# A change to a kernel

A Trainium2 kernel in Tile. Each change is traced through the code before it is run; then its result is given, and at the end why.

## The inputs

From the reference program:

~~~python
D_MODEL = 1024
BATCH = 1
SEQ = 256
DEPTH = 2
MEM_LEN = 256
CHUNK = 64
Q_BLOCK = 128
ROPE_THETA = 10000.0
EPS = 1e-6
NEG_BIG = -1e30
DIFF_HEADS = 8
DIFF_HD = 64
DIFF_VD = 2 * DIFF_HD
DIFF_W = DIFF_HEADS * DIFF_VD
LRU_W = D_MODEL
LRU_BLOCKS = 8
LRU_BW = LRU_W // LRU_BLOCKS
CONV_W = 4
RG_C = 8.0
XATTN_HEADS = 4
XATTN_HD = D_MODEL // XATTN_HEADS
XATTN_W = XATTN_HEADS * XATTN_HD
N_BRANCH = 3
D_FF = 4 * D_MODEL
IN_SPLITS = (
    2 * DIFF_HEADS * DIFF_HD,
    2 * DIFF_HEADS * DIFF_HD,
    DIFF_W,
    LRU_W,
    LRU_W,
    XATTN_W,
    N_BRANCH * D_MODEL,
)
N_IN = sum(IN_SPLITS)
kernel_name = 'hybrid_diffattn_rglru_memxattn_gated'
_drawn_inputs = setup_inputs
def setup_inputs(seed: int = 0) -> dict:
    key = jax.random.key(seed)
    ks = iter(jax.random.split(key, 40))
    f32 = jnp.float32
    def nrm(shape, scale):
        return jax.random.normal(next(ks), shape, f32) * scale
    def gain(shape):
        return 1.0 + 0.05 * jax.random.normal(next(ks), shape, f32)
    x = jax.random.normal(next(ks), (BATCH, SEQ, D_MODEL), f32)
    mem = jax.random.normal(next(ks), (BATCH, MEM_LEN, D_MODEL), f32)
    u = jax.random.uniform(next(ks), (DEPTH, LRU_W), f32, minval=0.9, maxval=0.999)
    a0 = u ** (1.0 / RG_C)
    rg_lambda = jnp.log(a0) - jnp.log1p(-a0)
    return {
        'x': x,
        'mem': mem,
        'norm_mix_pre': gain((DEPTH, D_MODEL)),
        'norm_mix_post': gain((DEPTH, D_MODEL)),
        'norm_mlp_pre': gain((DEPTH, D_MODEL)),
        'norm_mlp_post': gain((DEPTH, D_MODEL)),
        'norm_mem': gain((DEPTH, D_MODEL)),
        'w_in': nrm((DEPTH, D_MODEL, N_IN), D_MODEL ** -0.5),
        'b_gate': nrm((DEPTH, N_BRANCH, D_MODEL), 0.1),
        'lambda_q1': nrm((DEPTH, DIFF_HD), 0.1),
        'lambda_k1': nrm((DEPTH, DIFF_HD), 0.1),
        'lambda_q2': nrm((DEPTH, DIFF_HD), 0.1),
        'lambda_k2': nrm((DEPTH, DIFF_HD), 0.1),
        'diff_subln': gain((DEPTH, DIFF_VD)),
        'conv_w': nrm((DEPTH, CONV_W, LRU_W), CONV_W ** -0.5),
        'conv_b': nrm((DEPTH, LRU_W), 0.02),
        'rg_wa': nrm((DEPTH, LRU_BLOCKS, LRU_BW, LRU_BW), LRU_BW ** -0.5),
        'rg_ba': nrm((DEPTH, LRU_W), 0.1),
        'rg_wi': nrm((DEPTH, LRU_BLOCKS, LRU_BW, LRU_BW), LRU_BW ** -0.5),
        'rg_bi': nrm((DEPTH, LRU_W), 0.1),
        'rg_lambda': rg_lambda,
        'w_kv_mem': nrm((DEPTH, D_MODEL, 2 * XATTN_W), D_MODEL ** -0.5),
        'w_proj_attn': nrm((DEPTH, DIFF_W, D_MODEL), DIFF_W ** -0.5),
        'w_proj_lru': nrm((DEPTH, LRU_W, D_MODEL), LRU_W ** -0.5),
        'w_proj_mem': nrm((DEPTH, XATTN_W, D_MODEL), XATTN_W ** -0.5),
        'w_out': nrm((DEPTH, D_MODEL, D_MODEL), D_MODEL ** -0.5),
        'w_mlp_up': nrm((DEPTH, D_MODEL, D_FF), D_MODEL ** -0.5),
        'w_mlp_down': nrm((DEPTH, D_FF, D_MODEL), D_FF ** -0.5),
    }
def setup_inputs(seed=0):
    import zlib
    import numpy as np
    out = dict(_drawn_inputs(seed))
    spreads = {}
    factors = {'norm_mem': 6.607,
     'lambda_k1': 13.75,
     'rg_ba': 28.264,
     'rg_bi': 13.903,
     'diff_subln': 5.463,
     'conv_b': 4.204,
     'lambda_q2': 8.0,
     'lambda_k2': 8.0,
     'rg_wa': 2.879}
    for name, (base, spread) in spreads.items():
        noise = np.random.default_rng([zlib.crc32(name.encode()), seed]).standard_normal(out[name].shape)
        drawn = base * np.exp(spread * noise) if base else spread * noise
        out[name] = __import__('jax').numpy.asarray(drawn.astype(out[name].dtype))
    for name, factor in factors.items():
        out[name] = (out[name] * factor).astype(out[name].dtype)
    return out
~~~

## The kernel

This version passes the check below. Lines that stand in the diff are not repeated here, as marked.

~~~python
import math
from contextlib import ExitStack
import concourse.bass as bass
import concourse.tile as tile
from concourse import mybir
from concourse._compat import with_exitstack
from concourse.masks import make_identity
F32 = mybir.dt.float32
F32R = mybir.dt.float32r
I32 = mybir.dt.int32
AF = mybir.ActivationFunctionType
ALU = mybir.AluOpType
AX = mybir.AxisListType
DEPTH = 2
D = 1024
S = 256
HEADS = 8
XH = 4
EPS = 1e-6
NEG_BIG = -1e30
# ... lines 21 to 34 stand in the diff
        for j in range(4):
            out += [("g%d" % b, j), (pj, j)]
    out += [("wo", j) for j in range(4)]
    return out
def kv_plan(l):
    return [("mk", j) for j in range(4)] + [("mv", j) for j in range(4)]
def full_plan():
    out = []
    for l in range(DEPTH):
        out += [(l,) + c for c in layer_plan(l)]
        if l + 1 < DEPTH:
            out += [(l + 1,) + c for c in kv_plan(l + 1)[:4]]
        out += [(l, "up", j) for j in range(16)]
        out += [(l, "dn", j) for j in range(16)]
        if l + 1 < DEPTH:
            out += [(l + 1,) + c for c in kv_plan(l + 1)[4:]]
    return out
@with_exitstack
def trunk(ctx, tc, x_in, mem_in, w_in, par_in, lamv_in, post_in, rope_in, out):
    nc = tc.nc
# ... lines 55 to 62 stand in the diff
    ps_sc = ctx.enter_context(tc.tile_pool(name="pssc", bufs=1, space=bass.MemoryType.PSUM))
    ps_at = ctx.enter_context(tc.tile_pool(name="psat", bufs=2, space=bass.MemoryType.PSUM))
    def a8(name, dt=F32):
        return p_a8.tile([128, 2048], dt, tag="a8", name=name)
    def f8(t):
        return t.rearrange("p (k n) -> p k n", k=8)
    def tmp(name, dt=F32):
        return p_tmp.tile([128, 512], dt, tag="tmp", name=name)
    def sm(name, n):
        return p_sm.tile([128, n], F32, tag="sm_" + name, name=name)
    def sc():
        return ps_sc.tile([128, 1024], F32, tag="sc", name="sc")
    def acc():
        return ps_acc.tile([128, 512], F32, tag="acc", name="acc")
    def at():
# ... lines 78 to 90 stand in the diff
        t = a8("mem%d" % l)
        for i in range(2):
            nc.sync.dma_start(out=t[:, i * 1024:(i + 1) * 1024], in_=mem_in[i * 128:(i + 1) * 128, :])
        mem_t[l] = t
    load_mem(0)
    xt = const.tile([128, 2, 1024], F32, name="xt")
    for i in range(2):
        nc.sync.dma_start(out=xt[:, i, :], in_=x_in[i * 128:(i + 1) * 128, :])
    plan = full_plan()
    state = {"dma": 0, "split": 0, "use": 0}
    raw_t, hl_t = {}, {}
    def issue_dma(i):
        if plan[i][1] == "rg":
            t = a8("rgw")
        else:
# ... lines 106 to 143 stand in the diff
            dve.tensor_tensor(lo, src, hi.bitcast(F32), op=ALU.subtract)
# ... lines 145 to 169 stand in the diff
        a = sm("na", n)
        dve.tensor_scalar(v, ss, mul, EPS, op0=ALU.mult, op1=ALU.add)
        dve.tensor_scalar(y.bitcast(I32), v.bitcast(I32), 1, None, op0=ALU.logical_shift_right)
        dve.tensor_scalar(y.bitcast(I32), y.bitcast(I32), -1, 0x5F3759DF, op0=ALU.mult, op1=ALU.add)
        for _ in range(3):
            dve.tensor_tensor(a, y, y, op=ALU.mult)
# ... lines 176 to 226 stand in the diff
        dve.tensor_scalar(nba, par[:, :, P_BA, :], -1.0, None, op0=ALU.mult)
        dve.tensor_scalar(hbi, par[:, :, P_BI, :], 0.5, None, op0=ALU.mult)
        dve.tensor_scalar(hbg, par[:, :, P_BG:P_BG + 3, :], 0.5, None, op0=ALU.mult)
        lm = par[:, :, P_LAM, :]
        e = sm("spe", npar).rearrange("p (l k) -> p l k", l=DEPTH)
        s = sm("sps", npar).rearrange("p (l k) -> p l k", l=DEPTH)
        q = sm("spq", npar).rearrange("p (l k) -> p l k", l=DEPTH)
        o = sm("spo", npar).rearrange("p (l k) -> p l k", l=DEPTH)
        act.activation(out=e, in_=lm, func=AF.Abs)
        act.activation(out=e, in_=e, func=AF.Exp, scale=-1.0)
        dve.tensor_scalar(s, e, 2.0, None, op0=ALU.add)
        dve.reciprocal(s, s)
        dve.tensor_tensor(s, s, e, op=ALU.mult)
        dve.tensor_tensor(q, s, s, op=ALU.mult)
        dve.tensor_scalar(o, q, 1.0 / 13, 1.0 / 11, op0=ALU.mult, op1=ALU.add)
        for d in (9, 7, 5, 3, 1):
            dve.tensor_tensor(o, o, q, op=ALU.mult)
            dve.tensor_scalar(o, o, 1.0 / d, None, op0=ALU.add)
        dve.tensor_tensor(o, o, s, op=ALU.mult)
# ... lines 246 to 252 stand in the diff
        act.activation(out=sv, in_=sv, func=AF.Exp)
        for l in range(DEPTH):
            li = 0.8 - 0.6 * math.exp(-0.3 * l)
            dve.tensor_tensor(lam[:, l:l + 1], sv[:, 2 * l:2 * l + 1], sv[:, 2 * l + 1:2 * l + 2], op=ALU.subtract)
# ... lines 257 to 273 stand in the diff
        mh, ml = mhat.pop(l)
# ... lines 275 to 286 stand in the diff
        kh, kl = (f8(t) for t in kmem.pop(l))
        vh, vl = (t.rearrange("p (t n) -> p t n", t=2) for t in vmem.pop(l))
        yh, yl = ym
        for h in range(XH):
            ps = at()
            for t in range(2):
                o = ps[:, t * 256:(t + 1) * 256]
                ts = slice(t * 128, (t + 1) * 128)
                n = 0
                for k in (2 * h, 2 * h + 1):
                    for a, b in ((qh, kh), (qh, kl), (ql, kh)):
                        pe.matmul(o, a[:, k, ts], b[:, k, :], start=(n == 0), stop=(n == 5))
                        n += 1
            nm = sm("xnm", 2)
            dve.tensor_reduce(nm, ps.rearrange("p (t n) -> p t n", t=2), axis=AX.X, op=ALU.max, negate=True)
            e = tmp("xe")
            s = sm("xs", 2)
            for t in range(2):
                act.activation(out=e[:, t * 256:(t + 1) * 256], in_=ps[:, t * 256:(t + 1) * 256], func=AF.Exp,
                               bias=nm[:, t:t + 1], accum_out=s[:, t:t + 1])
            r = sm("xr", 2)
            dve.reciprocal(r, s)
            for t in range(2):
                dve.tensor_scalar(e[:, t * 256:(t + 1) * 256], e[:, t * 256:(t + 1) * 256], r[:, t:t + 1], None,
                                  op0=ALU.mult)
            yield
            pt = at()
            for m in range(2):
                for t in range(2):
                    pe.transpose(pt[:, m * 256 + t * 128:m * 256 + (t + 1) * 128],
                                 e[:, t * 256 + m * 128:t * 256 + (m + 1) * 128], ident)
            ph, pl = tmp("xph", F32R), tmp("xpl", F32R)
            split_to(ph, pl, pt)
            yield
            po = at()
            for i in range(2):
                o = po[:, i * 256:(i + 1) * 256]
                fs = slice((2 * h + i) * 128, (2 * h + i + 1) * 128)
                n = 0
                for m in range(2):
                    ms = slice(m * 256, (m + 1) * 256)
                    for a, b in ((vh, ph), (vh, pl), (vl, ph)):
                        pe.matmul(o, a[:, m, fs], b[:, ms], start=(n == 0), stop=(n == 5))
                        n += 1
            sl = slice(h * 512, (h + 1) * 512)
            split_to(yh[:, sl], yl[:, sl], po)
            yield
    def conv(l, j, ps, xc):
        for i in range(2):
            f = 2 * j + i
            o = f8(xc)[:, f, :]
            z = ps[:, i * 256:(i + 1) * 256]
            cw = [par[:, l, P_CONV + c, f:f + 1] for c in range(4)]
            act.activation(out=o, in_=z, func=AF.Identity, scale=cw[3], bias=par[:, l, P_CB, f:f + 1])
            for c in (2, 1, 0):
                d = 3 - c
# ... lines 343 to 351 stand in the diff
        wv = rgw.rearrange("p (c n d) -> p c n d", c=2, n=8)
        xv = f8(xc)
        ev, av, tv = a8("lE"), a8("lA"), a8("lT")
        for j in range(4):
            sl = slice(j * 512, (j + 1) * 512)
            e, a, ti, xs = ev[:, sl], av[:, sl], tv[:, sl], xc[:, sl]
            pr = at()
            for i in range(2):
                f = 2 * j + i
                pe.matmul(pr[:, i * 256:(i + 1) * 256], wv[:, 0, f, :], xv[:, f, :], start=True, stop=True)
            for i in range(2):
# ... lines 363 to 369 stand in the diff
            for i in range(2):
                f = 2 * j + i
                pe.matmul(pi[:, i * 256:(i + 1) * 256], wv[:, 1, f, :], xv[:, f, :], start=True, stop=True)
            for i in range(2):
# ... lines 374 to 386 stand in the diff
        yield
        for j in range(4):
            sl = slice(j * 512, (j + 1) * 512)
            dve.tensor_tensor(tv[:, sl], tv[:, sl], ev[:, sl], op=ALU.mult)
        dve.memset(f8(av)[:, :, 0:1], 0.0)
        yield
        dve.tensor_tensor_scan(xc, av, tv, 0.0, op0=ALU.mult, op1=ALU.add)
        yield
        yh, yl = yl_
        for j in range(4):
            sl = slice(j * 512, (j + 1) * 512)
            dve.scalar_tensor_tensor(xc[:, sl], xc[:, sl], 0.5, g2[:, sl], op0=ALU.mult, op1=ALU.mult)
            split_to(yh[:, sl], yl[:, sl], xc[:, sl])
            yield
    def rope_T(which, n, t, ps, dst):
        cs = rope[:, t, 2 * which, :].unsqueeze(1).to_broadcast([128, 8, 64])
        sn = rope[:, t, 2 * which + 1, :]
        z = ps.rearrange("p (g d) -> p g d", g=8)
        m1, m2 = tmp("rp1"), tmp("rp2")
        v1, v2 = (m.rearrange("p (g d) -> p g d", g=8) for m in (m1, m2))
        dve.tensor_tensor(v1, z, cs, op=ALU.mult)
        dve.tensor_tensor(v2[:, :, 0:32], z[:, :, 32:64], sn[:, 0:32].unsqueeze(1).to_broadcast([128, 8, 32]), op=ALU.mult)
        dve.tensor_tensor(v2[:, :, 32:64], z[:, :, 0:32], sn[:, 32:64].unsqueeze(1).to_broadcast([128, 8, 32]), op=ALU.mult)
        dve.tensor_tensor(m1, m1, m2, op=ALU.add)
        pt = at()
        for i in range(4):
            pe.transpose(pt[:, i * 128:(i + 1) * 128], m1[:, i * 128:(i + 1) * 128], ident)
        act.copy(f8(dst)[:, 4 * n:4 * n + 4, t * 128:(t + 1) * 128], pt.rearrange("p (h t) -> p h t", h=4))
    def attn(l, qT, kT, va, ya):
        qv, kv = f8(qT), f8(kT)
        vv = va.rearrange("p (t n) -> p t n", t=2)
        yh, yl = (f8(t) for t in ya)
        for g in range(2):
            pts = []
            for h in range(4 * g, 4 * g + 4):
                pb = []
                ps = sc().rearrange("p (c n) -> p c n", c=2)
                for b in range(2):
                    nk = 128 * (b + 1)
                    sv = ps[:, :, 128 * b:128 * b + nk]
                    for c in range(2):
                        cs = slice(64 * c, 64 * c + 64)
                        pe.matmul(sv[:, c, :], qv[cs, h, b * 128:(b + 1) * 128], kv[cs, h, 0:nk],
                                  start=True, stop=True)
                    dve.memset(sv[0:64, :, nk - 64:nk], NEG_BIG)
                    nm = sm("anm", 2)
                    dve.tensor_reduce(nm, sv, axis=AX.X, op=ALU.max, negate=True)
                    e = tmp("ae")
                    ss = sm("as", 2)
                    for c in range(2):
                        act.activation(out=e[:, c * nk:(c + 1) * nk], in_=sv[:, c, :], func=AF.Exp,
                                       bias=nm[:, c:c + 1], accum_out=ss[:, c:c + 1])
                    r = sm("ar", 2)
                    dve.reciprocal(r, ss)
                    dve.tensor_scalar(e[:, nk:2 * nk], e[:, nk:2 * nk], r[:, 1:2], lam[:, l:l + 1], op0=ALU.mult,
                                      op1=ALU.mult)
                    dve.scalar_tensor_tensor(e[:, 0:nk], e[:, 0:nk], r[:, 0:1], e[:, nk:2 * nk], op0=ALU.mult,
                                             op1=ALU.subtract)
                    pb.append(e)
                    yield
                pt = at()
# ... lines 448 to 454 stand in the diff
            for b in range(2):
                po = at()
                for i in range(4):
                    h = 4 * g + i
                    o = po[:, i * 128:(i + 1) * 128]
                    hs = slice(h * 128, (h + 1) * 128)
                    for m in range(b + 1):
                        c0 = 128 * (b + m)
                        pe.matmul(o, pts[i][:, c0:c0 + 128], vv[:, m, hs], start=(m == 0), stop=(m == b))
                sq = tmp("asq")
                act.activation(out=sq, in_=po, func=AF.Square)
                ss = sm("ass", 4)
                dve.tensor_reduce(ss, sq.rearrange("p (h d) -> p h d", h=4), axis=AX.X, op=ALU.add)
                r = rsqrt(ss, 4, 1.0 / 128)
                o = tmp("ao")
                dve.tensor_tensor(o.rearrange("p (h d) -> p h d", h=4), po.rearrange("p (h d) -> p h d", h=4),
                                  r.unsqueeze(2).to_broadcast([128, 4, 128]), op=ALU.mult)
                yield
                pt = at()
                for i in range(4):
                    pe.transpose(pt[:, i * 128:(i + 1) * 128], o[:, i * 128:(i + 1) * 128], ident)
# ... lines 476 to 483 stand in the diff
    for l in range(DEPTH):
        if l > 0:
# ... lines 486 to 553 stand in the diff
                    dve.scalar_tensor_tensor(th, th, 1.0, ps, op0=ALU.add, op1=ALU.mult)
# ... lines 555 to 599 stand in the diff
    w = np.empty((len(plan), 128, 2048), np.float32)
# ... lines 601 to 607 stand in the diff
        if nm == "rg":
            for c, key in enumerate(("rg_wa", "rg_wi")):
                w[i, :, c * 1024:(c + 1) * 1024] = inp[key][l].transpose(1, 0, 2).reshape(128, 1024)
        elif nm in ("q", "k", "v"):
            w[i] = tok_chunk(inp["w_in"][l], W_IN_COLS[nm] + 512 * (j // 2), 512 * (j % 2))
        elif nm in W_IN_COLS:
            w[i] = feat_chunk(inp["w_in"][l], W_IN_COLS[nm] + 256 * j)
        elif nm == "mk":
            w[i] = feat_chunk(inp["w_kv_mem"][l], 256 * j)
        elif nm == "mv":
            w[i] = tok_chunk(inp["w_kv_mem"][l], 1024 + 512 * (j // 2), 512 * (j % 2))
        elif nm in proj:
            w[i] = feat_chunk(inp[proj[nm]][l], 256 * j)
        else:
            m = inp[tok[nm]][l]
            nk = m.shape[0] // 512
            w[i] = tok_chunk(m, 512 * (j // nk), 512 * (j % nk))
    par = np.empty((128, DEPTH * NVEC * 8 + DEPTH), np.float32)
    for l in range(DEPTH):
        vec = [inp["norm_mix_pre"][l], inp["norm_mlp_pre"][l], inp["norm_mem"][l]]
        vec += [inp["conv_w"][l, c] for c in range(4)]
        vec += [inp["conv_b"][l], inp["rg_ba"][l], inp["rg_bi"][l], inp["rg_lambda"][l]]
        vec += [inp["b_gate"][l, b] for b in range(3)]
        for v, a in enumerate(vec):
            c0 = (l * NVEC + v) * 8
            par[:, c0:c0 + 8] = a.reshape(8, 128).T
        par[:, DEPTH * NVEC * 8 + l] = inp["diff_subln"][l]
    lamv = np.stack([np.stack([inp[k][l] for k in ("lambda_q1", "lambda_q2", "lambda_k1", "lambda_k2")])
                     for l in range(DEPTH)]).astype(np.float32)
    post = np.stack([inp[k][l] for l in range(DEPTH) for k in ("norm_mix_post", "norm_mlp_post")])
    pos = np.arange(S, dtype=np.float32)
    inv = (1.0 / (np.float32(10000.0) ** (np.arange(32, dtype=np.float32) / np.float32(32)))).astype(np.float32)
    ang = (pos[:, None] * inv[None, :]).astype(np.float32)
    c, s = np.cos(ang), np.sin(ang)
    kc, ks = np.concatenate([c, c], 1), np.concatenate([-s, s], 1)
    tab = np.stack([kc * 0.125, ks * 0.125, kc, ks], 1).astype(np.float32)
    rope = np.ascontiguousarray(tab.reshape(2, 128, 4, 64).transpose(1, 0, 2, 3))
    return {
        "x": np.ascontiguousarray(inp["x"][0]),
        "mem": np.ascontiguousarray(inp["mem"][0]),
        "w": w,
        "par": par,
        "lamv": lamv,
        "post": np.ascontiguousarray(post),
        "rope": rope,
    }
def kernel(**inputs):
    import numpy as _np
    import concourse.bacc as _bacc
    import concourse.tile as _tile
    from concourse import mybir as _mybir
    from concourse.bass_utils import run_bass_kernel_spmd as _run
    arrays = pack(_np, {k: _np.asarray(v) for k, v in inputs.items()})
    nc = _bacc.Bacc("TRN2", target_bir_lowering=False, num_devices=1)
    args, feed = [], {}
    for name, a in arrays.items():
        feed["in_" + name] = a
        args.append(nc.dram_tensor("in_" + name, a.shape, _mybir.dt.from_np(a.dtype), kind="ExternalInput").ap())
    args.append(nc.dram_tensor("out_0", (S, D), F32, kind="ExternalOutput").ap())
    with _tile.TileContext(nc) as tc:
        trunk(tc, *args)
    r = _run(nc, [feed], core_ids=[0])
    return r.results[0]["out_0"].reshape(1, S, D)
~~~

## The check

Each version is built for the chip and then run in the instruction-level simulator with its race detector on. The run must end, and the outputs must be finite and agree with the reference within bounds. A version can fail by a data race, a semaphore race, a deadlock, NaN or inf, wrong values, a read of memory that it has not written, or a refusal by the build. The simulator fills memory that was never written with NaN and refuses most reads of bytes that still belong to an earlier tile. Tile gives a tile its slot at its first write; tiles of one tag take their slots in the order in which the code first writes them, while other ready work may be reordered; a deadlock over slots is found when the kernel is built.

## Change 1, to the kernel above

~~~diff
--- before.py
+++ after.py
@@ -21,14 +21,15 @@
 RG_C = 8.0
 P_MIX, P_MLP, P_MEM, P_CONV, P_CB, P_BA, P_BI, P_LAM, P_BG = 0, 1, 2, 3, 7, 8, 9, 10, 11
 NVEC = 14
+AHEAD = 4
 def layer_plan(l):
     out = []
     if l == 0:
         out += kv_plan(0)
+    out += [("x", j) for j in range(4)]
+    out += [("rg", 0)]
     out += [("xq", j) for j in range(4)]
-    out += [("x", j) for j in range(4)]
     out += [("y", j) for j in range(4)]
-    out += [("rg", 0)]
     for nm in "qkv":
         out += [(nm, j) for j in range(4)]
     for b, pj in ((2, "pm"), (1, "pl"), (0, "pa")):
@@ -55,8 +56,8 @@
     act, dve, pe, pool = nc.scalar, nc.vector, nc.tensor, nc.gpsimd
     const = ctx.enter_context(tc.tile_pool(name="const", bufs=1))
     p_raw = ctx.enter_context(tc.tile_pool(name="raw", bufs=3))
-    p_hl = ctx.enter_context(tc.tile_pool(name="hl", bufs=2))
-    p_a8 = ctx.enter_context(tc.tile_pool(name="a8", bufs=14))
+    p_hl = ctx.enter_context(tc.tile_pool(name="hl", bufs=5))
+    p_a8 = ctx.enter_context(tc.tile_pool(name="a8", bufs=13))
     p_tmp = ctx.enter_context(tc.tile_pool(name="tmp", bufs=6))
     p_sm = ctx.enter_context(tc.tile_pool(name="sm", bufs=4))
     ps_acc = ctx.enter_context(tc.tile_pool(name="psacc", bufs=4, space=bass.MemoryType.PSUM))
@@ -78,13 +79,15 @@
         return ps_at.tile([128, 512], F32, tag="at", name="at")
     ident = const.tile([128, 128], F32, name="ident")
     make_identity(nc, ident)
+    ones = const.tile([128, 128], F32, name="ones")
+    dve.memset(ones, 1.0)
     par = const.tile([128, DEPTH, NVEC, 8], F32, name="par")
     act.dma_start(out=par, in_=par_in[:, 0:DEPTH * NVEC * 8].rearrange("p (l v k) -> p l v k", l=DEPTH, v=NVEC))
     subln = const.tile([128, DEPTH], F32, name="subln")
     act.dma_start(out=subln, in_=par_in[:, DEPTH * NVEC * 8:DEPTH * NVEC * 8 + DEPTH])
     rope = const.tile([128, 2, 4, 64], F32, name="rope")
     act.dma_start(out=rope, in_=rope_in)
-    lamv = const.tile([128, DEPTH, 4, 64], F32, name="lamv")
+    lamv = tmp("lamv").rearrange("p (l c d) -> p l c d", l=DEPTH, c=4)
     act.dma_start(out=lamv, in_=lamv_in.partition_broadcast(128))
     mem_t = {}
     def load_mem(l):
@@ -106,38 +109,39 @@
             t = p_raw.tile([128, 2048], F32, tag="raw", name="raw")
         nc.sync.dma_start(out=t, in_=w_in[i])
         raw_t[i] = t
-    def issue_split(i):
+    def issue_split(u):
+        i, half = divmod(u, 2)
         if plan[i][1] == "rg":
-            hl_t[i] = raw_t.pop(i)
+            hl_t[u] = raw_t[i]
             return
-        r = raw_t.pop(i)
-        h = p_hl.tile([128, 2048], F32R, tag="wh", name="wh")
-        lo = p_hl.tile([128, 2048], F32R, tag="wl", name="wl")
+        r = raw_t[i][:, half * 1024:(half + 1) * 1024]
+        h = p_hl.tile([128, 1024], F32R, tag="wh", name="wh")
+        lo = p_hl.tile([128, 1024], F32R, tag="wl", name="wl")
         act.copy(h, r)
         dve.tensor_tensor(lo, r, h.bitcast(F32), op=ALU.subtract)
-        hl_t[i] = (h, lo)
-    def weights(l, name, j):
-        i = state["use"]
-        assert plan[i] == (l, name, j), (plan[i], (l, name, j))
+        hl_t[u] = (h, lo)
+    def weights(l, name, j, half):
+        u = state["use"]
+        i = u // 2
+        assert plan[i] == (l, name, j) and u % 2 == half, (plan[i], (l, name, j, half))
         while state["dma"] < min(i + 4, len(plan)):
             issue_dma(state["dma"])
             state["dma"] += 1
-        while state["split"] < min(i + 2, len(plan)):
+        while state["split"] < min(u + AHEAD, 2 * len(plan)):
             issue_split(state["split"])
             state["split"] += 1
         state["use"] += 1
-        return hl_t.pop(i)
-    side = []
-    def pump(n):
-        while n > 0 and side:
+        return hl_t.pop(u)
+    def pump(q, n):
+        while n > 0 and q:
             try:
-                next(side[0])
+                next(q[0])
                 n -= 1
             except StopIteration:
-                side.pop(0)
-    def flush():
-        while side:
-            pump(1)
+                q.pop(0)
+    def flush(q):
+        while q:
+            pump(q, 1)
     def split_to(hi, lo, src, scale=None):
         if scale is None:
             act.copy(hi, src)
@@ -145,25 +149,25 @@
         else:
             act.activation(out=hi, in_=src, func=AF.Copy, scale=scale)
             dve.scalar_tensor_tensor(lo, src, scale, hi.bitcast(F32), op0=ALU.mult, op1=ALU.subtract)
-    def mm_feat(ps, w, a):
-        wh, wl = (f8(t) for t in w)
+    def mm_feat(ps, key, a):
         ah, al = (f8(t) for t in a)
         for j in range(2):
+            wh, wl = (f8(t) for t in weights(*key, j))
             o = ps[:, j * 256:(j + 1) * 256]
             for k in range(8):
-                sl = slice(j * 128, (j + 1) * 128)
-                pe.matmul(o, wh[:, k, sl], ah[:, k, :], start=(k == 0), stop=False)
-                pe.matmul(o, wh[:, k, sl], al[:, k, :], start=False, stop=False)
-                pe.matmul(o, wl[:, k, sl], ah[:, k, :], start=False, stop=(k == 7))
-    def mm_tok(pss, w, a_of, first, last):
-        wh, wl = (t.rearrange("p (k n) -> p k n", k=4) for t in w)
-        for t in range(2):
-            for k in range(4):
-                ah, al = a_of(k)
+                pe.matmul(o, wh[:, k, :], ah[:, k, :], start=(k == 0), stop=False)
+                pe.matmul(o, wh[:, k, :], al[:, k, :], start=False, stop=False)
+                pe.matmul(o, wl[:, k, :], ah[:, k, :], start=False, stop=(k == 7))
+    def mm_tok(pss, key, a_of, first, last):
+        for half in range(2):
+            wh, wl = (t.rearrange("p (k n) -> p k n", k=2) for t in weights(*key, half))
+            for t in range(2):
                 sl = slice(t * 128, (t + 1) * 128)
-                pe.matmul(pss[t], ah[:, sl], wh[:, k, :], start=(first and k == 0), stop=False)
-                pe.matmul(pss[t], ah[:, sl], wl[:, k, :], start=False, stop=False)
-                pe.matmul(pss[t], al[:, sl], wh[:, k, :], start=False, stop=(last and k == 3))
+                for k in range(2):
+                    ah, al = a_of(2 * half + k)
+                    pe.matmul(pss[t], ah[:, sl], wh[:, k, :], start=(first and half == 0 and k == 0), stop=False)
+                    pe.matmul(pss[t], ah[:, sl], wl[:, k, :], start=False, stop=False)
+                    pe.matmul(pss[t], al[:, sl], wh[:, k, :], start=False, stop=(last and half == 1 and k == 1))
     def rsqrt(ss, n, mul):
         v = sm("nv", n)
         y = sm("ny", n)
@@ -176,51 +180,67 @@
             dve.scalar_tensor_tensor(a, a, -0.5, v, op0=ALU.mult, op1=ALU.mult)
             dve.scalar_tensor_tensor(y, a, 1.5, y, op0=ALU.add, op1=ALU.mult)
         return y
-    def prenorm(src, gain, name):
+    def transposed(src, gain, name):
         h = a8(name + "h", F32R)
         lo = a8(name + "l", F32R)
-        hat = a8(name + "x").rearrange("p (t n) -> p t n", t=2)
-        ss = sm("ss", 2)
-        for t in range(2):
-            act.activation(out=hat[:, t, :], in_=src[:, t, :], func=AF.Square, accum_out=ss[:, t:t + 1])
-        r = rsqrt(ss, 2, 1.0 / D)
-        for t in range(2):
-            if t == 0:
-                dve.tensor_scalar(hat[:, t, :], src[:, t, :], r[:, t:t + 1], None, op0=ALU.mult)
-            else:
-                act.activation(out=hat[:, t, :], in_=src[:, t, :], func=AF.Copy, scale=r[:, t:t + 1])
         for j in range(4):
             ps = at()
             for i in range(2):
                 for t in range(2):
                     f = 2 * j + i
-                    pe.transpose(ps[:, i * 256 + t * 128:i * 256 + (t + 1) * 128], hat[:, t, f * 128:(f + 1) * 128], ident)
+                    pe.transpose(ps[:, i * 256 + t * 128:i * 256 + (t + 1) * 128], src[:, t, f * 128:(f + 1) * 128], ident)
             for i in range(2):
                 f = 2 * j + i
                 split_to(f8(h)[:, f, :], f8(lo)[:, f, :], ps[:, i * 256:(i + 1) * 256], gain[:, f:f + 1])
         return h, lo
-    def postnorm(l, which, banks):
+    def rms(src, junk):
+        ss = sm("ss", 2)
+        for t in range(2):
+            act.activation(out=junk[:, t, :], in_=src[:, t, :], func=AF.Square, accum_out=ss[:, t:t + 1])
+        return rsqrt(ss, 2, 1.0 / D)
+    def prenorm(src, gain, name):
+        hat = a8(name + "x").rearrange("p (t n) -> p t n", t=2)
+        r = rms(src, hat)
+        dve.tensor_scalar(hat[:, 0, :], src[:, 0, :], r[:, 0:1], None, op0=ALU.mult)
+        act.activation(out=hat[:, 1, :], in_=src[:, 1, :], func=AF.Copy, scale=r[:, 1:2])
+        return transposed(hat, gain, name)
+    def row_of(r, row):
+        ps = at()
+        for t in range(2):
+            dg = p_sm.tile([128, 128], F32, tag="diag", name="diag", bufs=1)
+            dve.tensor_scalar(dg, ident, r[:, t:t + 1], None, op0=ALU.mult)
+            pe.matmul(ps[:, t * 128:(t + 1) * 128], ones, dg, start=True, stop=True)
+        act.copy(row, ps[:, 0:256])
+    def rows2(row):
+        return row.unsqueeze(1).to_broadcast([128, 2, 256])
+    def two(ap):
+        return ap.rearrange("p (i n) -> p i n", i=2)
+    def post_begin(l, which):
         gb = a8("gb")[:, 0:1024]
         act.dma_start(out=gb, in_=post_in[2 * l + which].partition_broadcast(128))
-        ss4 = sm("ss4", 4)
-        for n in range(2):
-            for t in range(2):
-                j = tmp("junk")
-                act.activation(out=j, in_=banks[n][t], func=AF.Square, accum_out=ss4[:, 2 * n + t:2 * n + t + 1])
+        return gb, sm("ss4", 4), a8("yg").rearrange("p (n t m) -> p n t m", n=2, t=2)
+    def post_half(st, n, pss):
+        gb, ss4, yg = st
+        for t in range(2):
+            j = tmp("junk")
+            act.activation(out=j, in_=pss[t], func=AF.Square, accum_out=ss4[:, 2 * n + t:2 * n + t + 1])
+            dve.tensor_tensor(yg[:, n, t, :], pss[t], gb[:, n * 512:(n + 1) * 512], op=ALU.mult)
+    def post_end(st):
+        gb, ss4, yg = st
         ss = sm("ssp", 2)
         dve.tensor_tensor(ss, ss4[:, 0:2], ss4[:, 2:4], op=ALU.add)
         r = rsqrt(ss, 2, 1.0 / D)
-        for t in range(2):
-            for n in range(2):
+        for n in range(2):
+            for t in range(2):
                 sl = slice(n * 512, (n + 1) * 512)
-                y = tmp("pn")
-                dve.scalar_tensor_tensor(y, banks[n][t], r[:, t:t + 1], gb[:, sl], op0=ALU.mult, op1=ALU.mult)
-                dve.tensor_tensor(xt[:, t, sl], xt[:, t, sl], y, op=ALU.add)
+                dve.scalar_tensor_tensor(xt[:, t, sl], yg[:, n, t, :], r[:, t:t + 1], xt[:, t, sl], op0=ALU.mult,
+                                         op1=ALU.add)
     npar = DEPTH * 8
     nba = const.tile([128, DEPTH, 8], F32, name="nba")
     hbi = const.tile([128, DEPTH, 8], F32, name="hbi")
     hbg = const.tile([128, DEPTH, 3, 8], F32, name="hbg")
     csp = const.tile([128, DEPTH, 8], F32, name="csp")
+    ncsp = const.tile([128, DEPTH, 8], F32, name="ncsp")
     sgain = const.tile([128, DEPTH], F32, name="sgain")
     lam = const.tile([128, DEPTH], F32, name="lam")
     def params():
@@ -246,7 +266,8 @@
         dve.tensor_scalar(e, lm, -1.0, 0.0, op0=ALU.mult, op1=ALU.max)
         dve.scalar_tensor_tensor(o, o, 2.0, e, op0=ALU.mult, op1=ALU.add)
         dve.tensor_scalar(csp, o, RG_C, None, op0=ALU.mult)
-        pr = const.tile([128, DEPTH, 2, 64], F32, name="lampr")
+        dve.tensor_scalar(ncsp, o, -RG_C, None, op0=ALU.mult)
+        pr = tmp("lampr")[:, 0:DEPTH * 128].rearrange("p (l c d) -> p l c d", l=DEPTH, c=2)
         dve.tensor_tensor(pr, lamv[:, :, 0:2, :], lamv[:, :, 2:4, :], op=ALU.mult)
         sv = sm("lams", DEPTH * 2)
         dve.tensor_reduce(sv, pr.rearrange("p l c d -> p (l c) d"), axis=AX.X, op=ALU.add)
@@ -257,17 +278,22 @@
             dve.tensor_scalar(lam[:, l:l + 1], lam[:, l:l + 1], li, None, op0=ALU.add)
             dve.tensor_scalar(sgain[:, l:l + 1], subln[:, l:l + 1], 1.0 - li, None, op0=ALU.mult)
     kmem, vmem, mhat = {}, {}, {}
-    def mem_norm(l):
-        mhat[l] = prenorm(mem_t.pop(l).rearrange("p (t n) -> p t n", t=2), par[:, l, P_MEM, :], "mh")
+    mrow = const.tile([128, 256], F32, name="mrow")
+    mr = const.tile([128, 2], F32, name="mr")
+    def mem_rms():
+        dve.tensor_copy(mr, rms(mem_t[0].rearrange("p (t n) -> p t n", t=2), a8("mj").rearrange("p (t n) -> p t n", t=2)))
+        row_of(mr, mrow)
+    def mem_transposed(l):
+        mhat[l] = transposed(mem_t[l].rearrange("p (t n) -> p t n", t=2), par[:, l, P_MEM, :], "mh")
     def mem_keys(l):
         kh, kl = a8("kh", F32R), a8("kl", F32R)
         for j in range(4):
-            w = weights(l, "mk", j)
             ps = acc()
-            mm_feat(ps, w, mhat[l])
+            mm_feat(ps, (l, "mk", j), mhat[l])
             sl = slice(j * 512, (j + 1) * 512)
-            split_to(kh[:, sl], kl[:, sl], ps)
-            pump(2)
+            k = tmp("k")
+            dve.tensor_tensor(two(k), two(ps), rows2(mrow), op=ALU.mult)
+            split_to(kh[:, sl], kl[:, sl], k)
         kmem[l] = (kh, kl)
     def mem_values(l):
         vh, vl = (a8(n, F32R) for n in ("vh", "vl"))
@@ -275,12 +301,10 @@
         for n in range(2):
             pss = [acc(), acc()]
             for c in range(2):
-                w = weights(l, "mv", 2 * n + c)
-                mm_tok(pss, w, lambda k: (f8(mh)[:, 4 * c + k, :], f8(ml)[:, 4 * c + k, :]), c == 0, c == 1)
-                pump(2)
+                mm_tok(pss, (l, "mv", 2 * n + c), lambda k: (f8(mh)[:, 4 * c + k, :], f8(ml)[:, 4 * c + k, :]), c == 0, c == 1)
             for t in range(2):
                 sl = slice(t * 1024 + n * 512, t * 1024 + (n + 1) * 512)
-                split_to(vh[:, sl], vl[:, sl], pss[t])
+                split_to(vh[:, sl], vl[:, sl], pss[t], mr[:, t:t + 1])
         vmem[l] = (vh, vl)
     def xattn(l, xq, ym):
         qh, ql = (f8(t) for t in xq)
@@ -343,9 +367,8 @@
                 dve.scalar_tensor_tensor(o[:, d:], z[:, 0:S - d], cw[c], o[:, d:], op0=ALU.mult, op1=ALU.add)
     def gelu2(ps, g):
         q = tmp("gq")
-        act.activation(out=q, in_=ps, func=AF.Square)
-        dve.tensor_scalar(q, q, 0.044715, 1.0, op0=ALU.mult, op1=ALU.add)
-        dve.tensor_tensor(q, q, ps, op=ALU.mult)
+        act.activation(out=q, in_=ps, func=AF.Square, scale=math.sqrt(0.044715))
+        dve.scalar_tensor_tensor(q, q, 1.0, ps, op0=ALU.add, op1=ALU.mult)
         act.activation(out=q, in_=q, func=AF.Tanh, scale=math.sqrt(2.0 / math.pi))
         dve.scalar_tensor_tensor(g, q, 1.0, ps, op0=ALU.add, op1=ALU.mult)
     def lru(l, xc, rgw, g2, yl_):
@@ -363,7 +386,8 @@
                 f = 2 * j + i
                 act.activation(out=f8(ev)[:, f, :], in_=pr[:, i * 256:(i + 1) * 256], func=AF.Exp, scale=-1.0,
                                bias=nba[:, l, f:f + 1])
-            dve.tensor_scalar(e, e, 1.0, None, op0=ALU.add)
+            act.add(e, e, 1.0)
+            yield
             dve.reciprocal(e, e)
             yield
             pi = at()
@@ -374,13 +398,15 @@
                 f = 2 * j + i
                 act.activation(out=f8(tv)[:, f, :], in_=pi[:, i * 256:(i + 1) * 256], func=AF.Tanh, scale=0.5,
                                bias=hbi[:, l, f:f + 1])
-                dve.tensor_scalar(f8(ev)[:, f, :], f8(ev)[:, f, :], csp[:, l, f:f + 1], None, op0=ALU.mult)
             dve.scalar_tensor_tensor(ti, ti, 1.0, xs, op0=ALU.add, op1=ALU.mult)
             yield
-            act.activation(out=a, in_=e, func=AF.Exp, scale=-1.0)
-            act.activation(out=e, in_=e, func=AF.Tanh)
+            for i in range(2):
+                f = 2 * j + i
+                act.activation(out=f8(av)[:, f, :], in_=f8(ev)[:, f, :], func=AF.Exp, scale=ncsp[:, l, f:f + 1])
+                act.activation(out=f8(ev)[:, f, :], in_=f8(ev)[:, f, :], func=AF.Tanh, scale=csp[:, l, f:f + 1])
+            yield
             q = tmp("lq")
-            dve.tensor_tensor(q, a, a, op=ALU.mult)
+            act.activation(out=q, in_=a, func=AF.Square)
             dve.scalar_tensor_tensor(e, q, 1.0, e, op0=ALU.add, op1=ALU.mult)
             yield
         act.activation(out=ev, in_=ev, func=AF.Sqrt, scale=0.25)
@@ -448,7 +474,7 @@
                 pe.transpose(pt[:, 0:128], pb[0][:, 0:128], ident)
                 pe.transpose(pt[:, 128:256], pb[1][:, 0:128], ident)
                 pe.transpose(pt[:, 256:384], pb[1][:, 128:256], ident)
-                p = p_tmp.tile([128, 384], F32, tag="pT", name="pT")
+                p = p_tmp.tile([128, 384], F32, tag="pT", name="pT", bufs=5)
                 act.copy(p, pt[:, 0:384])
                 pts.append(p)
                 yield
@@ -476,8 +502,9 @@
                 split_to(yh[:, 4 * g:4 * g + 4, b * 128:(b + 1) * 128], yl[:, 4 * g:4 * g + 4, b * 128:(b + 1) * 128],
                          pt.rearrange("p (h t) -> p h t", h=4), sgain[:, l:l + 1])
                 yield
+    mem_transposed(0)
+    mem_rms()
     params()
-    mem_norm(0)
     mem_keys(0)
     hx = prenorm(xt, par[:, 0, P_MIX, :], "h")
     mem_values(0)
@@ -486,68 +513,67 @@
             hx = prenorm(xt, par[:, l, P_MIX, :], "h")
             mem_values(l)
         hh, hl = hx
+        xc = a8("xc")
+        for j in range(4):
+            ps = acc()
+            mm_feat(ps, (l, "x", j), hx)
+            conv(l, j, ps, xc)
+        weights(l, "rg", 0, 0)
+        rgw = weights(l, "rg", 0, 1)
+        g2 = a8("g2")
+        ylr = (a8("ylh", F32R), a8("yll", F32R))
+        s_lru = [lru(l, xc, rgw, g2, ylr)]
         xq = (a8("xqh", F32R), a8("xql", F32R))
         for j in range(4):
-            w = weights(l, "xq", j)
             ps = acc()
-            mm_feat(ps, w, hx)
+            mm_feat(ps, (l, "xq", j), hx)
             sl = slice(j * 512, (j + 1) * 512)
             split_to(xq[0][:, sl], xq[1][:, sl], ps, (D // XH) ** -0.5)
+            pump(s_lru, 1)
         ym = (a8("ymh", F32R), a8("yml", F32R))
-        side.append(xattn(l, xq, ym))
-        xc = a8("xc")
-        for j in range(4):
-            w = weights(l, "x", j)
+        s_x = [xattn(l, xq, ym)]
+        for j in range(4):
             ps = acc()
-            mm_feat(ps, w, hx)
-            conv(l, j, ps, xc)
-            pump(2)
-        g2 = a8("g2")
-        for j in range(4):
-            w = weights(l, "y", j)
-            ps = acc()
-            mm_feat(ps, w, hx)
+            mm_feat(ps, (l, "y", j), hx)
             gelu2(ps, g2[:, j * 512:(j + 1) * 512])
-            pump(2)
-        flush()
-        rgw = weights(l, "rg", 0)
-        ylr = (a8("ylh", F32R), a8("yll", F32R))
-        side.append(lru(l, xc, rgw, g2, ylr))
+            pump(s_lru, 1)
+            pump(s_x, 1)
         qT, kT, va = a8("qT"), a8("kT"), a8("va")
         for which, nm in enumerate("qkv"):
             for n in range(2):
                 pss = [acc(), acc()]
                 for c in range(2):
-                    w = weights(l, nm, 2 * n + c)
-                    mm_tok(pss, w, lambda k: (f8(hh)[:, 4 * c + k, :], f8(hl)[:, 4 * c + k, :]), c == 0, c == 1)
-                    pump(2)
+                    mm_tok(pss, (l, nm, 2 * n + c), lambda k: (f8(hh)[:, 4 * c + k, :], f8(hl)[:, 4 * c + k, :]), c == 0, c == 1)
+                    pump(s_lru, 1)
+                    pump(s_x, 1)
                 for t in range(2):
                     if nm == "v":
                         act.copy(va[:, t * 1024 + n * 512:t * 1024 + (n + 1) * 512], pss[t])
                     else:
                         rope_T(which, n, t, pss[t], (qT, kT)[which])
-        flush()
+        flush(s_x)
         ya = (a8("yah", F32R), a8("yal", F32R))
-        side.append(attn(l, qT, kT, va, ya))
+        s_a = [attn(l, qT, kT, va, ya)]
         mg = a8("mg")
-        mh, ml = a8("mgh", F32R), a8("mgl", F32R)
         for b, pj, yb in ((2, "pm", ym), (1, "pl", ylr), (0, "pa", ya)):
+            if b == 1:
+                flush(s_lru)
             if b == 0:
-                flush()
+                flush(s_a)
+                mh, ml = a8("mgh", F32R), a8("mgl", F32R)
             for j in range(4):
                 sl = slice(j * 512, (j + 1) * 512)
-                w = weights(l, "g%d" % b, j)
                 ps = acc()
-                mm_feat(ps, w, hx)
+                mm_feat(ps, (l, "g%d" % b, j), hx)
                 th = tmp("th")
                 for i in range(2):
                     f = 2 * j + i
                     act.activation(out=th[:, i * 256:(i + 1) * 256], in_=ps[:, i * 256:(i + 1) * 256], func=AF.Tanh,
                                    scale=0.5, bias=hbg[:, l, b, f:f + 1])
-                pump(2)
-                w = weights(l, pj, j)
+                pump(s_lru, 1)
+                pump(s_a, 2)
                 ps = acc()
-                mm_feat(ps, w, yb)
+                mm_feat(ps, (l, pj, j), yb)
                 if b == 2:
                     dve.scalar_tensor_tensor(mg[:, sl], th, 1.0, ps, op0=ALU.add, op1=ALU.mult)
                 else:
@@ -555,45 +581,46 @@
                     dve.tensor_tensor(mg[:, sl], mg[:, sl], th, op=ALU.add)
                 if b == 0:
                     split_to(mh[:, sl], ml[:, sl], mg[:, sl], 0.5)
-                pump(2)
-        banks = []
+                pump(s_lru, 1)
+                pump(s_a, 2)
+        st = post_begin(l, 0)
         for n in range(2):
             pss = [acc(), acc()]
             for c in range(2):
-                w = weights(l, "wo", 2 * n + c)
-                mm_tok(pss, w, lambda k: (f8(mh)[:, 4 * c + k, :], f8(ml)[:, 4 * c + k, :]), c == 0, c == 1)
-            banks.append(pss)
+                mm_tok(pss, (l, "wo", 2 * n + c), lambda k: (f8(mh)[:, 4 * c + k, :], f8(ml)[:, 4 * c + k, :]), c == 0, c == 1)
+            post_half(st, n, pss)
+        post_end(st)
+        hx = transposed(xt, par[:, l, P_MLP, :], "h")
+        hrow = p_sm.tile([128, 256], F32, tag="hrow", name="hrow", bufs=1)
+        row_of(rms(xt, a8("xj").rearrange("p (t n) -> p t n", t=2)), hrow)
         if l + 1 < DEPTH:
             load_mem(l + 1)
-            mem_norm(l + 1)
-        postnorm(l, 0, banks)
-        hx = prenorm(xt, par[:, l, P_MLP, :], "h")
-        if l + 1 < DEPTH:
+            mem_transposed(l + 1)
             mem_keys(l + 1)
         sqs = [(a8("sqh", F32R), a8("sql", F32R)) for _ in range(4)]
         for j in range(16):
-            w = weights(l, "up", j)
             ps = acc()
-            mm_feat(ps, w, hx)
+            mm_feat(ps, (l, "up", j), hx)
             r = tmp("r")
-            act.activation(out=r, in_=ps, func=AF.Relu)
-            dve.scalar_tensor_tensor(r, ps, 0.0, r, op0=ALU.max, op1=ALU.mult)
+            dve.scalar_tensor_tensor(two(r), two(ps), 0.0, rows2(hrow), op0=ALU.max, op1=ALU.mult)
+            act.activation(out=r, in_=r, func=AF.Square)
             sl = slice((j % 4) * 512, (j % 4 + 1) * 512)
             split_to(sqs[j // 4][0][:, sl], sqs[j // 4][1][:, sl], r)
-        banks = []
+        st = post_begin(l, 1)
         for n in range(2):
             pss = [acc(), acc()]
             for c in range(8):
-                w = weights(l, "dn", 8 * n + c)
                 def a_of(k):
                     f = 4 * c + k
                     h, lo = sqs[f // 8]
                     return f8(h)[:, f % 8, :], f8(lo)[:, f % 8, :]
-                mm_tok(pss, w, a_of, c == 0, c == 7)
-            banks.append(pss)
-        postnorm(l, 1, banks)
-    for t in range(2):
-        nc.sync.dma_start(out=out[t * 128:(t + 1) * 128, :], in_=xt[:, t, :])
+                mm_tok(pss, (l, "dn", 8 * n + c), a_of, c == 0, c == 7)
+            post_half(st, n, pss)
+        post_end(st)
+    for n in range(2):
+        for t in range(2):
+            sl = slice(n * 512, (n + 1) * 512)
+            nc.sync.dma_start(out=out[t * 128:(t + 1) * 128, sl], in_=xt[:, t, sl])
 W_IN_COLS = {"q": 0, "k": 1024, "v": 2048, "x": 3072, "y": 4096, "xq": 5120, "g0": 6144, "g1": 7168, "g2": 8192}
 def pack(np, inp):
     plan = full_plan()
@@ -601,7 +628,7 @@
     proj = {"pm": "w_proj_mem", "pl": "w_proj_lru", "pa": "w_proj_attn", "up": "w_mlp_up"}
     tok = {"wo": "w_out", "dn": "w_mlp_down"}
     def feat_chunk(m, c0):
-        return m[:, c0:c0 + 256].reshape(8, 128, 256).transpose(1, 0, 2).reshape(128, 2048)
+        return m[:, c0:c0 + 256].reshape(8, 128, 2, 128).transpose(1, 2, 0, 3).reshape(128, 2048)
     def tok_chunk(m, c0, k0):
         return m[k0:k0 + 512, c0:c0 + 512].reshape(4, 128, 512).transpose(1, 0, 2).reshape(128, 2048)
     for i, (l, nm, j) in enumerate(plan):
~~~

### Trace

1. The diff, in its order.
- Plan: layer order becomes x, rg, xq, y; `AHEAD = 4` added.
- Pools: `hl` 2 to 5 bufs with tiles halved to 1024 columns; `a8` 14 to 13 bufs; `ps_at` stays 2, `ps_acc` stays 4.
- Constants: `ones` added; `lamv` and `lampr` move to tag `tmp`; `ncsp`, `mrow`, `mr` added.
- `issue_split`/`weights` count half chunks; `pump`/`flush` take a queue.
- `mm_feat`, `mm_tok` fetch halves themselves; `feat_chunk` packs by half.
- `transposed`, `rms`, `row_of` split out; the postnorm becomes `post_begin`, `post_half`, `post_end`, with `yg` in `a8`.
- Memory rms applied after the key and value matmuls; `gelu2` shortened; `lru` has more yields; `pT` has 5 bufs.
- Main loop: `lru` starts in the xq loop, `xattn` in the y loop, `attn` in the gate loops; up rows are scaled by `hrow`; the output DMA is split in four.

2. Space. Old large pools: hl 32, a8 112, raw 24, tmp 12, pT 9 KiB, 189 in all. New: 40, 104, 24, 12, 7.5, 187.5 in all. Constants lose 3 KiB (`lamv`, `lampr`) and gain about 1.5 KiB (`ones`, `mrow`); `diag` and `hrow` add 1.5 KiB. With xt 8, rope 2, par 0.875 and about 4.3 KiB of small tiles, the total is near 205.2 KiB. In bytes: 192000 (large) + 13184 (xt, rope, par, ident, ones, mrow: 8192+2048+896+512+512+1024) + 576 + 4352 = 210112, against about 208 KiB. It fits.

3. Weight indices. Layer 0: mk 0-3, mv 4-7, x 8-11, rg 12, xq 13-16, y 17-20. Uses follow that order; `weights(l, "rg", 0, 0)` and `(…, 0, 1)` take u = 24 and 25. At u = 2i, chunk i+3 is fetched while raw i+1 (its second half unsplit) and i+2 are held: 3 raw slots. At u = 0 four DMAs are emitted; the fourth waits for raw 0, whose splits do not depend on it. Tag `wh` holds u to u+3, 4 of 5. No fault.

4. Packing. `reshape(8, 128, 2, 128).transpose(1, 2, 0, 3)` gives p, half, k, n. The half slice is 1024 columns, viewed as 8 by 128. This matches `wh[:, k, :]`. A token chunk's half holds k = 0,1 or 2,3, matching `a_of(2 * half + k)`. Start is at half 0, k 0 only; stop at half 1, k 1. Closed.

5. Early data. `lamv` is 2·4·64 = 512 columns of a `tmp` tile, written by the DMA and read in `params()`; no other `tmp` tile is first written between. `row_of`: ones times diag(r) puts r[n] in every row, and `mrow` is written before `mem_keys`. `mr` is written before `mem_values`. Closed.

6. Arithmetic. Square with scale sqrt(0.044715) gives 0.044715z², so the next line gives (1 + 0.044715z²)z. `ncsp` is −`csp`, so a = exp(−csp·gate), as before. Relu(ps)·r, then squared, equals the square of the scaled relu. Closed.

7. The `a8` slots. The tag now has 13. Question: are more than 13 tiles alive at some first write? Walk layer 0 in order of first writes.
- mem0, mhh, mhl, mj: 4; mem0 and mj then end, leaving 2.
- kh, kl: 4. Then hat, h, lo: 7; hat ends, 6.
- vh, vl: 8; mhh and mhl end, 6: kh, kl, vh, vl, hh, hl.
- xc at x j=0: 7.
- rgw: `weights` with i = 9 fetches up to index 12, and `issue_dma` takes `a8("rgw")`: 8.
- xqh, xql at xq j=0: 10.

8. `pump(s_lru, 1)` in the xq loop runs four times. The first four yields in `lru` for j=0 are: after `act.add(e, e, 1.0)`; after the reciprocal; after the `ti` product; after the `ncsp` Exp and `csp` Tanh.
- Pump 1 writes ev: 11.
- Pump 3 writes tv (`out=f8(tv)[:, f, :]`): 12.
- Pump 4 writes av (`out=f8(av)[:, f, :]`): 13.
All of this precedes the y loop.

9. At y j=0, `gelu2(ps, g2[:, …])` makes the first write of g2: tile 14. The 13 holders and their remaining readers:
- kh, kl, vh, vl, xqh, xql: `xattn`, not pumped before this point.
- hh, hl: y, q, k, v and gate matmuls.
- xc, ev, tv, av: `lru` blocks 1 to 3 and the scan.
- rgw: `pr` and `pi` matmuls of blocks 1 to 3.
None has seen its last access in code order.

10. Is this only a matter of code order, with reordering able to free a slot? The `xattn` group could free kh, kl and xq by running the scores of all four heads. Head 0 ends in `split_to(yh[:, sl], yl[:, sl], po)`, the first write of ymh, which stands after g2 in tag order (third `s_x` pump, y j=2). It cannot get a slot before g2 does. So `po` of head 0 keeps one of the two `at` slots. The other can serve head 1's `ps` and `pt` in turn, then head 1's `po` takes it and is held by the same blocked write. The `ps` of heads 2 and 3 come later in tag `at`, so neither the keys nor the queries end. vh and vl need the later heads' `po` too.

11. Can rgw end? Its last reader is the block 3 `pi` matmul. Steps per block are 5; after the first four pumps, block 1 starts at y j=1, and block 2's `pr` comes 5 pumps later, at the third q pump. Head 1's `po` is at the second q pump (y pumps give head 0's three steps and head 1's `ps`; q pumps give `pt`, `po`). The block 2 `pr` stands behind that `po`, and behind `rope_T`'s `at` tiles. It is unreachable, so rgw stays, and with it ev, av, tv and xc.

12. Can hh, hl end? The four y outputs each hold an `acc` bank until their final write to g2. All four `acc` slots are then held, and the q projections cannot get one. So hh and hl stay as well. All 13 holders wait on something behind g2, and g2 waits for one of them: a cycle.

13. Does 14 slots explain the old version's build? There `xattn` was completed before `lru` began. In code order its peak near the rg fetch was kh, kl, vh, vl, hh, hl, xq 2, ym 2, xc, g2 = 12, within 14. The new overlap holds the `xattn` operands and the `lru` workspaces together, with one slot fewer. The disagreement is explained by the moved generator start.

14. Remaining places. `flush(s_lru)` stands before branch 1 reads `ylr`, and `flush(s_a)` before `ya` is read. `hrow` and `diag` have one buffer each, with no overlapping first write that depends on a later reader. Nothing there comes before the stall.

15. Weighing. The one fault found is certain on any schedule that keeps first writes of a tag in code order: g2 needs a fourteenth `a8` slot while 13 tiles each wait on work behind it. The build should find this cycle, before any value is computed. The forecast is a deadlock over slots.

Verdict before the run: it deadlocks (chance of passing: 4 in 100).

### Result

The version deadlocked.

~~~text
DeadlockException: Deadlock detected!
Tile g2_970 (needed by I-1304, InstTensorScalarPtr from kernel.py::373) is waiting for a slot of tag 'a8' of pool 'a8' (bufs=13); all of that tag's slots are held by hh_511, hl_512, kh_218, kl_219, lA_1037, lE_1036, lT_1038, rgw_768, vh_549, vl_550, xc_699, xqh_973, xql_974.
Tile acc_1586 (needed by I-1594, InstMatmult from kernel.py::168) is waiting for a slot of tag 'acc' (without tag= or offset=, a tile's tag is its name) of pool 'psacc' (bufs=4); all of that tag's slots are held by acc_1241, acc_1331, acc_1410, acc_1490.
Tile wh_1637 (needed by I-1639, InstTensorCopy from kernel.py::120) is waiting for a slot of tag 'wh' (without tag= or offset=, a tile's tag is its name) of pool 'hl' (bufs=5); all of that tag's slots are held by wh_1441, wh_1493, wh_1521, wh_1590, wh_1606.
Tile raw_1713 (needed by I-1714, InstDMACopy from kernel.py::110) is waiting for a slot of tag 'raw' (without tag= or offset=, a tile's tag is its name) of pool 'raw' (bufs=3); all of that tag's slots are held by raw_1491, raw_1588, raw_1635.
If the tiles on a line above must be live at the same time, raise bufs= for their tag or give some of them another tag.
  line 694, in kernel: with _tile.TileContext(nc) as tc:
~~~

## Trying a fix

Steps 8 to 12 found it: `g2_970`, needed at `kernel.py::373`, is the fourteenth `a8` tile against `bufs=13`. The early `pump(s_lru, 1)` calls set it off by adding `lE_1036`, `lT_1038` and `lA_1037`. A repair must start them after `xattn` has released its six operands.

~~~diff
--- before.py
+++ after.py
@@ -530,5 +530,4 @@
             sl = slice(j * 512, (j + 1) * 512)
             split_to(xq[0][:, sl], xq[1][:, sl], ps, (D // XH) ** -0.5)
-            pump(s_lru, 1)
         ym = (a8("ymh", F32R), a8("yml", F32R))
         s_x = [xattn(l, xq, ym)]
@@ -537,6 +536,5 @@
             mm_feat(ps, (l, "y", j), hx)
             gelu2(ps, g2[:, j * 512:(j + 1) * 512])
-            pump(s_lru, 1)
-            pump(s_x, 1)
+            pump(s_x, 3)
         qT, kT, va = a8("qT"), a8("kT"), a8("va")
         for which, nm in enumerate("qkv"):
@@ -545,6 +543,5 @@
                 for c in range(2):
                     mm_tok(pss, (l, nm, 2 * n + c), lambda k: (f8(hh)[:, 4 * c + k, :], f8(hl)[:, 4 * c + k, :]), c == 0, c == 1)
-                    pump(s_lru, 1)
-                    pump(s_x, 1)
+                    pump(s_lru, 2)
                 for t in range(2):
                     if nm == "v":
~~~

Twelve `s_x` pumps finish `xattn` in the y loop, peaking at 13 `a8` tiles; seven remain. `lru` workspaces and q, k, v raise that to at most 13, and 24 `lru` pumps precede `mg`. Space is unchanged. The risk is layer 0's MLP: in code order `sql` and later `yg` are fourteenth, but the remaining up matmuls, then the n=1 down matmuls in the other two `acc` slots, can run ahead and free slots. Chance of passing: 82 in 100.

The patched version passed the check.

The run confirms that the patched version builds and computes within bounds with 13 `a8` slots, though it was not run on a chip. The patch cures the fault. The try's "must" is too strong: the rule asks only that no first write of the tag wait on tiles that cannot end before it, and starting `lru` after `xattn` is one way to meet it. It gives up the overlap of `lru` with the xq and y loops, and of `xattn` with the q and k projections. The pass is consistent with the forecast's reordering in layer 0's MLP, but shows no schedule. No hunk was tested alone.

## Why change 1 failed

The rule: first writes of one tag go in code order, as the stated check says, and a slot frees only after its tile's last access. Before the change, the `pump(2)` calls in the x and y loops completed `xattn` before `side.append(lru(l, xc, rgw, g2, ylr))`, so the operands of the one and the workspaces of the other were never live together, and the tag had 14 slots.

On a chip. The build stops while the instructions are being ordered, so no program exists and nothing reaches a chip.

The trace in hindsight. Steps 7 to 9 decided it, and their recount holds. Step 12's four held `acc` banks agree with the message. Step 2's 210112 bytes recounts correctly, and the build reported no lack of space. Steps 10 and 11 reason about what reordering could free; the message shows the cycle is not escaped, but lists no waiting `at` tile, so the exact `at` holders stay likely. The arithmetic of steps 4 and 6 was not reached in the failing version; the patched version keeps it and passed. The last sentence of step 14 is false for `diag`: `mem_rms()` calls `row_of(mr, mrow)`, which writes `dg` before `g2` is first written. This does no harm, since each `dg` is free once its matmul has read it.

To carry over. When a generator is started earlier in a kernel whose large tiles share one tag, list the tag's live tiles at every later first write in code order, with each pump counted. Where the count exceeds the slots, check whether any holder can end without a tile that comes later in that tag, whether it needs that tile directly or through the slots of another tag, as `hh` and `hl` do through `acc`.
